# Gated linear mixing, convolution feed-forward, then latent softmax attention with output projection

A Trainium2 kernel in raw Bass, and a series of changes to it. Each change is traced through the code, then its result is given.

The kernel writes one program per engine and orders them with semaphores alone. The sync engine loads 131 weight units into `wstage`, and the pool engine splits each into `wh` and `wl` in a ring of slots, released to the tensor engine by `w_split` and handed back by `unit_done`. Matmuls add high and low products in PSUM, and the scalar and vector engines form the high and low parts of the activations. In the attention, eight heads run in two groups of 512 queries each: scores, softmax with its row maximum, transposes into `pth` and `ptl`, then value matmuls into `bank(6)`. The vector engine multiplies `bank(6)` by a gate held in `rstd[:, 0:HT]`, puts the product in `rstd[:, HT:T]` and posts `og_ready`; the scalar engine stores it to `heads` and posts `head_out`.

## The inputs

The reference program's inputs, by name, type and shape:

~~~text
x: float32 [1, 1024, 1024]
norm_mix_pre: float32 [1, 1024]
norm_mix_post: float32 [1, 1024]
norm_ffn_pre: float32 [1, 1024]
norm_ffn_post: float32 [1, 1024]
w_in: float32 [1, 1024, 3104]
conv_a: float32 [1, 3, 512]
gate_up_fwd: float32 [1, 16, 256]
gate_bias_fwd: float32 [1, 256]
gate_up_bwd: float32 [1, 16, 256]
gate_bias_bwd: float32 [1, 256]
gla_head_norm: float32 [1, 128]
w_out: float32 [1, 1024, 1024]
w_up: float32 [1, 1024, 5632]
conv_ffn: float32 [1, 3, 5632]
w_down: float32 [1, 2816, 1024]
l0_norm_2: float32 [1024]
l0_w_in_2: float32 [1024, 1728]
l0_q_norm_2: float32 [384]
l0_w_uq_2: float32 [384, 1536]
l0_kv_norm_2: float32 [256]
l0_w_ukv_2: float32 [256, 2048]
l0_w_out_2: float32 [1024, 1024]
l1_norm_2: float32 [1024]
l1_w_in_2: float32 [1024, 4096]
l1_conv_w_2: float32 [3, 3072]
l1_conv_b_2: float32 [3072]
l1_filt_w1_2: float32 [33, 64]
l1_filt_b1_2: float32 [64]
l1_filt_w2_2: float32 [64, 64]
l1_filt_b2_2: float32 [64]
l1_filt_w3_2: float32 [64, 64]
l1_filt_b3_2: float32 [64]
l1_filt_w4_2: float32 [64, 4096]
l1_filt_freq_2: float32 [64]
l1_filt_bias_2: float32 [2, 1024]
l1_w_out_2: float32 [1024, 1024]
final_norm_2: float32 [1024]
~~~

## The kernel

This version passes the check below. Parts that the changes do not touch are left out, as marked.

~~~python
from contextlib import ExitStack
import concourse.bass as bass
from concourse import mybir
ACT = mybir.ActivationFunctionType
ALU = mybir.AluOpType
AX = mybir.AxisListType
F32 = mybir.dt.float32
F32R = mybir.dt.float32r
U8 = mybir.dt.uint8
P = 128
T = 1024
HT = 512
D = 1024
KT = D // P
TT = T // P
FF = 2816
FT = FF // P
HEADS = 4
CH = 64
NCH = T // CH
DMA = 16
EPS = 1e-6
MH = 8
ROPE = 64
QR, KVR = 384, 256
QT, KVT = QR // P, KVR // P
CT = QT + KVT
SOFT = (P + ROPE) ** -0.5
RING = 3
STG = 2
U_CONV = 13
U_OUT = 25
U_FF = 33
U_LOOP = U_FF + 4
U_L0 = 99
U_ATT = 113
U_LAST = 123
NU = 131
C_PRE, C_POST, C_FPRE, C_FPOST, C_L0, C_FIN = (KT * n for n in range(6))
C_CN = 6 * KT
C_HN = C_CN + CT
C_BIAS = C_HN + 1
C_CA = C_BIAS + HEADS
C_CF = C_CA + 12
NC = C_CF + 6 * FT
def block_kernel(nc, xT, w_units, cols, w_gate, cos_t, sin_t, ident_t, mask_t, outT):
    ctx = ExitStack()
    with ctx:
        def sem(name):
            return ctx.enter_context(nc.semaphore(name))
        def sb(name, shape, dt=F32):
            return ctx.enter_context(nc.sbuf_tensor(name, shape, dt))
        def over(*tensors):
            with ExitStack() as s:
                return [s.enter_context(nc.sbuf_tensor(*t)) for t in tensors]
        mix = nc.dram_tensor("mix", (12 * P, T), F32, kind="Internal").ap()
        resid1 = nc.dram_tensor("resid1", (KT, P, T), F32, kind="Internal").ap()
        resid2 = nc.dram_tensor("resid2", (KT, P, T), F32, kind="Internal").ap()
        gates = nc.dram_tensor("gates", (MH, P, T), F32, kind="Internal").ap()
        heads = nc.dram_tensor("heads", (MH, P, T), F32, kind="Internal").ap()
# ... lines 61 to 63 left out
        epsc = sb("epsc", [P, 1])
        mask = sb("mask", [P, 2, HT], U8)
        wstage = sb("wstage", [P, STG, 8, P])
        wh = sb("wh", [P, RING, 8, P], F32R)
        wl = sb("wl", [P, RING, 8, P], F32R)
        rstd = sb("rstd", [P, T])
        root = sb("root", [P, T])
        sq = sb("sq", [P, 2, T])
        stat = sb("stat", [P, 8, 4])
        stat2 = sb("stat2", [P, 1])
        xin, = over(("xin", [P, KT, T], F32))
        spill, sgo, gc, gb, conv, prod = over(
            ("spill", [P, 3, T], F32), ("sgo", [P, T], F32), ("gc", [P, T], F32), ("gb", [P, T], F32),
            ("conv", [P, T], F32), ("prod", [P, T + 2], F32))
        qd, kd, vt, _s, scf, scb, ty, qk1 = over(
            ("qd", [P, T], F32), ("kd", [P, T], F32), ("vt", [P, T], F32), ("pad1", [P, T], F32),
            ("scf", [P, HT], F32), ("scb", [P, HT], F32), ("ty", [P, T], F32), ("qk1", [P, 2, T], F32))
        yo, = over(("yo", [P, KT, T], F32))
        ch, gspill = over(("ch", [P, CT, T], F32R), ("gspill", [P, 3, T], F32))
# ... lines 83 to 111 left out
        psum = ctx.enter_context(nc.psum_tensor("psum", [P, 8, HT], F32))
        def bank(n):
            return psum[:, n, :]
        def slot(n):
            return psum[:, 2 * n:2 * n + 2, :].rearrange("p a b -> p (a b)")
        def chunk_kv(c):
            q = c // 2
            return bank(4 + 2 * (c % 2) + q // 4)[:, q % 4 * P:q % 4 * P + P]
        w_loaded = [sem(f"w_loaded{i}") for i in range(STG)]
        w_high, w_split = sem("w_high"), sem("w_split")
        unit_done = sem("unit_done")
        const_in, x_in = sem("const_in"), [sem(f"x_in{k}") for k in range(KT)]
        ones_set, m01_set, pad_set = sem("ones_set"), sem("m01_set"), sem("pad_set")
        mask_set = sem("mask_set")
        h_hi, h_lo, sq_ready, sq_used = sem("h_hi"), sem("h_lo"), sem("sq_ready"), sem("sq_used")
        root_ready, rstd_ready, evac = sem("root_ready"), sem("rstd_ready"), sem("evac")
        go_silu, spilled = sem("go_silu"), [sem(f"spilled{j}") for j in range(3)]
        gate_done, gate_fn, la_ready, cum_ready = sem("gate_done"), sem("gate_fn"), sem("la_ready"), sem("cum_ready")
        prod_ready, conv_mid, conv_sum = sem("prod_ready"), sem("conv_mid"), sem("conv_sum")
        ya_hi, ya_lo = sem("ya_hi"), sem("ya_lo")
        q_in, k_in, v_in, g_in = sem("q_in"), sem("k_in"), sem("v_in"), sem("g_in")
        exp_qk, to_last, exp_last, prep_done = sem("exp_qk"), sem("to_last"), sem("exp_last"), sem("prep_done")
        kt_done, vt_done, kot_ready, vv_ready = sem("kt_done"), sem("vt_done"), sem("kot_ready"), sem("vv_ready")
# ... lines 135 to 157 left out
        def _(sync):
            def load(u, s, reuse):
                if reuse is not None:
                    sync.wait_ge(w_split, reuse)
                sync.dma_start(wstage[:, s], w_units[u]).then_inc(w_loaded[s], DMA)
            for u in range(STG):
                load(u, u, None)
            main = (U_ATT - STG) // STG
            with sync.Fori(0, main) as i:
                for j in range(STG):
                    load(i * STG + STG + j, j, i * STG + 1 + j)
            for u in range(STG + main * STG, NU):
                load(u, u % STG, u - STG + 1)
        @block.gpsimd
        def _(pool):
            pool.memset(ones[:, :], 1.0)
            pool.memset(epsc[:, :], EPS).then_inc(ones_set, 1)
            pool.memset(m01[:, :], 1.0).then_inc(m01_set, 1)
            pool.wait_ge(m01_set, 1)
            chunks = m01[:, :].rearrange("p (n c) -> p n c", c=CH)
            pool.memset(chunks[0:CH, :, 0:1], 0.0).then_inc(m01_set, 1)
            pool.wait_ge(m01_set, 2)
            pool.memset(chunks[CH:P, :, CH - 1:CH], 0.0).then_inc(m01_set, 1)
            pool.wait_ge(m01_set, 3)
            def split(u, s, slot_, loaded, used):
                pool.wait_ge(w_loaded[s], loaded)
                if used is not None:
                    pool.wait_ge(unit_done, used)
                pool.tensor_tensor(wh[:, slot_], wstage[:, s], ones[:, :].unsqueeze(1).to_broadcast([P, 8, P]),
                                   ALU.mult).then_inc(w_high, 1)
                pool.wait_ge(w_high, u + 1)
                pool.tensor_tensor(wl[:, slot_], wstage[:, s], wh[:, slot_].bitcast(F32),
                                   ALU.subtract).then_inc(w_split, 1)
            for u in range(6):
                split(u, u % STG, u % RING, DMA * (u // STG + 1), u - RING + 1 if u >= RING else None)
            main = U_ATT // 6
            with pool.Fori(1, main) as i:
                for j in range(6):
                    split(i * 6 + j, j % STG, j % RING, i * (3 * DMA) + DMA * (j // STG + 1),
                          i * 6 + (j - RING + 1))
            for u in range(6 * main, U_ATT):
                split(u, u % STG, u % RING, DMA * (u // STG + 1), u - RING + 1)
            for u in range(U_ATT, U_LAST):
                split(u, u % STG, 1 if (u - U_ATT) % 5 == 0 else 0, DMA * (u // STG + 1), u)
            for u in range(U_LAST, NU):
                split(u, u % STG, u % RING, DMA * (u // STG + 1), max(U_LAST, u - RING + 1))
        @block.tensor
        def _(pe):
            SPLIT = ((wh, 0), (wh, 1), (wl, 0))
            def products(out, wslot, b, x, xk, start, stop):
                for n, (w, part) in enumerate(SPLIT):
                    for half in range(2):
                        t = slice(half * HT, half * HT + HT)
                        mm = pe.matmul(out[:, t], w[:, wslot, b, :], x[part][:, xk, t],
                                       start=start and n == 0, stop=stop and n == 2)
                return mm
            def unit(out, wslot, x):
                for k in range(KT):
                    mm = products(out, wslot, k, x, k, k == 0, k == KT - 1)
                mm.then_inc(unit_done, 1)
            def first_unit(wslot, n):
                for k in range(KT):
                    pe.wait_ge(h_lo, n * KT + k + 1)
                    mm = products(slot(0), wslot, k, (hh, hl), k, k == 0, k == KT - 1)
                    if k == KT - 1:
                        mm.then_inc(unit_done, 1)
                    pe.wait_ge(sq_ready, n * KT + k + 1)
                    sums(slot(3), sq[:, k % 2, :], k == 0, k == KT - 1).then_inc(sq_used, 1)
            def sums(out, x, start=True, stop=True):
                for half in range(2):
                    t = slice(half * HT, half * HT + HT)
                    mm = pe.matmul(out[:, t], ones[:, :], x[:, t], start=start, stop=stop)
                return mm
            H = (hh, hl)
# ... lines 232 to 234 left out
            def spilled_units(i):
                for j in range(3):
                    pe.wait_ge(w_split, i * 3 + (j + 2))
                    if isinstance(i, int):
                        if j == 2:
                            pe.wait_ge(evac, 1)
                    else:
                        pe.wait_ge(evac, i * 3 + (j - 1))
                    unit(slot((1 + j) % 3), (1 + j) % 3, H)
            spilled_units(0)
            with pe.Fori(1, 4) as i:
                spilled_units(i)
            pe.wait_ge(const_in, 4 * DMA)
            for g in range(HEADS):
                pe.wait_ge(evac, 11 + g)
# ... lines 250 to 306 left out
            Y = [((yah, yal), k) for k in range(4)] + [((ybh, ybl), k) for k in range(4)]
            def out_unit(m, wslot, pslot):
                pe.wait_ge(w_split, m + (U_OUT + 1))
                if not isinstance(m, int):
                    pe.wait_ge(evac, m + 27)
                for k, (x, xk) in enumerate(Y):
                    if isinstance(m, int) and m == 0:
                        if k == 0:
                            pe.wait_ge(ya_lo, 4)
                        if k >= 4:
                            pe.wait_ge(yb_lo, k - 3)
                    mm = products(slot(pslot), wslot, k, x, xk, k == 0, k == KT - 1)
                mm.then_inc(unit_done, 1)
# ... lines 320 to 334 left out
                    pe.wait_ge(up_evac, j - 1)
                unit(slot(j % 2), (U_FF + j) % RING, H)
            def down(base, buf, groups, wslot=(U_LOOP + 4) % RING):
                pe.wait_ge(w_split, base + 2)
                pe.wait_ge(a_lo, groups * 2 + 2)
                for m in range(KT):
                    if not isinstance(groups, int) or groups or m >= 2:
                        pe.wait_ge(down_evac, groups * KT + (m - 1))
                    for kk in range(2):
                        mm = products(slot(2 + m % 2), (wslot + kk) % RING, m, (ah, al), 2 * buf + kk,
                                      kk == 0, kk == 1)
                    if m < KT - 1:
                        mm.then_inc(down_done, 1)
                    else:
                        mm.then_inc(unit_done, 2)
            def ff_group(i, d, first):
                base = i * 12 + (U_LOOP + 6 * d)
                for j in range(4):
                    pe.wait_ge(w_split, base + (j + 1))
                    pe.wait_ge(up_evac, i * 8 + (4 * (1 + d) + j - 1))
                    unit(slot(j % 2), (U_LOOP + j) % RING, H)
                if first:
                    pe.wait_ge(root_ready, 3)
                down(base + 4, d % 2, i * 2 + d)
            ff_group(0, 0, True)
            ff_group(0, 1, False)
            with pe.Fori(1, 5) as i:
                ff_group(i, 0, False)
                ff_group(i, 1, False)
            down(U_LOOP + 60, 0, 10, (U_LOOP + 60) % RING)
            pe.wait_ge(acc_step, 16)
            sums(slot(3), root[:, :]).then_inc(sum_done, 1)
            pe.wait_ge(w_split, U_L0 + 1)
            pe.wait_ge(up_evac, 44)
            pe.wait_ge(root_ready, 4)
            first_unit(0, 2)
            for j in range(1, 6):
                pe.wait_ge(w_split, U_L0 + j + 1)
                if j >= 3:
                    pe.wait_ge(evac, 37 + j - 2)
                unit(slot(j % 3), j % RING, H)
            def gate_unit(m, r):
                pe.wait_ge(w_split, m + (U_L0 + 7))
                pe.wait_ge(evac, m + 41)
                unit(slot(r), r, H)
# ... lines 380 to 393 left out
            def project(out, b0, tiles, t):
                for n, k in enumerate(tiles):
                    for m, (w, x) in enumerate(((wh, ch), (wh, cl), (wl, ch))):
                        mm = pe.matmul(out, w[:, 0, b0 + n, :], x[:, k, t], start=n == 0 and m == 0,
                                       stop=n == len(tiles) - 1 and m == 2)
                return mm
            def attend(g, hd):
                def scores(n):
                    q = slice(n * P, (n + 1) * P)
                    pe.wait_ge(s_exp, hd * 8 + (4 * g + n - 1)) if ready(g, n) else None
                    for half in range(2):
                        t = slice(half * HT, half * HT + HT)
                        for m, (a, b) in enumerate(((qnh, knh), (qnh, knl), (qnl, knh), (qps, kph), (qps, kpl))):
                            mm = pe.matmul(slot(n % 2)[:, t], a[:, g, q], b[:, t], start=m == 0, stop=m == 4)
                    mm.then_inc(s_done, 1)
                def turn(n):
                    pe.wait_ge(p_ready, hd * 8 + (4 * g + n + 1))
                    if g or n:
                        pe.wait_ge(pt_lo, hd * 8 + (4 * g + n))
                    for k in range(TT):
                        mm = pe.transpose(slot(2)[:, k * P:(k + 1) * P], pp[:, n % 2, k * P:(k + 1) * P], idn[:, :])
                    mm.then_inc(t_done, 1)
                def ready(g, n):
                    return g > 0 or n >= 2
                pe.wait_ge(qn_lo, hd * 2 + (g + 1))
                pe.wait_ge(qp_lo, hd * 2 + (g + 1))
                scores(0)
                scores(1)
                if g == 0:
                    t = slice(HT, T)
                    project(bank(7), 0, range(QT), t).then_inc(qn_done, 1)
                    pe.wait_ge(qn_lo, hd * 2 + 2)
                    project(bank(7), QT, range(QT), t).then_inc(qp_done, 1)
                for n in range(2, 4):
                    turn(n - 2)
                    scores(n)
                turn(2)
                turn(3)
                pe.wait_ge(pt_lo, hd * 8 + (4 * g + 4))
                pe.wait_ge(vc_ready, hd + 1)
                if g:
                    pe.wait_ge(og_ready, hd * 2 + (g + 1))
                for k in range(TT):
                    for m, (w, x) in enumerate(((vch, pth), (vch, ptl), (vcl, pth))):
                        mm = pe.matmul(bank(6), w[:, k, :], x[:, k, :], start=k == 0 and m == 0,
                                       stop=k == TT - 1 and m == 2)
                mm.then_inc(pv_done, 1)
            with pe.Fori(0, 2) as part:
                pe.wait_ge(w_split, part * 5 + (U_ATT + 1))
                for n in range(TT):
                    if n >= 4:
# ... lines 445 to 454 left out
                with pe.Fori(0, 4) as h4:
# ... lines 456 to 458 left out
                    for half in range(2):
                        t = slice(half * HT, half * HT + HT)
                        project(bank(half), 2 * QT, (QT, QT + 1), t).then_inc(k_done, 1)
                    t = slice(0, HT)
                    project(bank(2), 0, range(QT), t).then_inc(qn_done, 1)
                    project(bank(3), QT, range(QT), t).then_inc(qp_done, 1)
                    pe.wait_ge(k_lo, hd * 2 + 2)
                    attend(0, hd)
                    attend(1, hd)
                    pe.wait_ge(og_ready, hd * 2 + 3)
                    pe.matmul(bank(7)[:, 0:P], idn[:, :], ones[:, :], start=True, stop=True).then_inc(unit_done, 1)
            for m in range(KT):
                pe.wait_ge(w_split, U_LAST + m + 1)
                if m >= 3:
                    pe.wait_ge(evac, 51 + m - 2)
                for k in range(KT):
                    if m == 0:
                        pe.wait_ge(ol_ready, k + 1)
                    mm = products(slot(m % 3), (U_LAST + m) % RING, k, (oh, ol), k, k == 0, k == KT - 1)
                mm.then_inc(unit_done, 1)
            pe.wait_ge(facc_step, KT)
            sums(slot(3), root[:, :]).then_inc(sum_done, 1)
        @block.scalar
        def _(act):
            act.dma_start(col[:, :], cols).then_inc(const_in, DMA)
            for k in range(KT):
                act.dma_start(xin[:, k, :], xT[k]).then_inc(x_in[k], DMA)
            act.dma_start(wg[:, :, :], w_gate).then_inc(const_in, DMA)
            act.dma_start(idn[:, :], ident_t).then_inc(const_in, DMA)
            act.dma_start(rstd[:, 0:2 * P], mask_t).then_inc(const_in, DMA)
            def high_and_square(src, gain, n, k):
                act.activation(hh[:, k, :], src, ACT.Copy, scale=col[:, gain + k:gain + k + 1]).then_inc(h_hi, 1)
                if n * KT + k >= 2:
                    act.wait_ge(sq_used, n * KT + k - 1)
                act.activation(sq[:, k % 2, :], src, ACT.Square).then_inc(sq_ready, 1)
            def take_root(out, src, count, done, signal):
                act.activation(out, src, ACT.Sqrt, bias=epsc[:, :], scale=1.0 / count).then_inc(signal, 1)
            act.wait_ge(const_in, 4 * DMA)
            for k in range(KT):
                act.wait_ge(x_in[k], DMA)
# ... lines 499 to 502 left out
            def spills(i):
                for j in range(3):
                    act.wait_ge(evac, i * 3 + (j + 2))
                    if j == 2:
                        act.activation(spill[:, j, :], spill[:, j, :], ACT.Silu).then_inc(go_silu, 1)
                        act.wait_ge(go_silu, i + 1)
                    act.dma_start(mix[bass.ds(i * (3 * P) + j * P, P), :], spill[:, j, :]).then_inc(spilled[j], DMA)
# ... lines 510 to 522 left out
            def load_qk(h):
                for way in range(2):
                    rows = slice(CH * way, CH * way + CH)
                    for dst, base, s in ((qd, 0, q_in), (kd, 2, k_in)):
                        r = (base + h // 2) * 3 * P + h % 2 * CH
                        act.dma_start(dst[rows, :], mix[r:r + CH, :]).then_inc(s, DMA)
            def load_v(h):
                act.dma_start(vt[:, :], mix[(3 * h + 1) * P:(3 * h + 2) * P, :]).then_inc(v_in, DMA)
            def load_go(h):
                act.dma_start(sgo[:, :], mix[(3 * h + 2) * P:(3 * h + 3) * P, :]).then_inc(g_in, DMA)
            for s in spilled:
                act.wait_ge(s, 4 * DMA)
            load_qk(0)
            load_v(0)
            load_go(0)
            with act.Fori(0, 4) as j:
                act.wait_ge(prod_ready, j + 1)
                act.activation(conv[:, :], prod[:, 1:T + 1], ACT.Copy,
                               scale=col[:, bass.ds(j * 3 + (C_CA + 1), 1)]).then_inc(conv_mid, 1)
                act.wait_ge(conv_sum, j * 3 + 3)
                act.activation(yah[:, j, :], conv[:, :], ACT.Copy).then_inc(ya_hi, 1)
            def decays(h):
                act.wait_ge(cum_ready, 2 * h + 2)
                if h:
                    act.wait_ge(prep_done, h)
                else:
                    act.wait_ge(unit_done, U_OUT)
# ... lines 550 to 558 left out
            for h in range(HEADS):
                act.wait_ge(kt_done, h + 1)
                if h:
                    act.wait_ge(kv_done, h)
                act.activation(kot[:, :], slot(0), ACT.Copy).then_inc(kot_ready, 1)
                act.wait_ge(vt_done, h + 1)
                if h:
                    act.wait_ge(o_done, h)
                act.activation(vv[:, :], slot(1), ACT.Copy).then_inc(vv_ready, 1)
                if h + 1 < HEADS:
                    act.wait_ge(prep_done, h + 1)
# ... lines 570 to 576 left out
                act.wait_ge(o_norm, 3 * h + 3)
                act.activation(ybh[:, h, :], ty[:, :], ACT.Copy).then_inc(yb_hi, 1)
                if h + 1 < HEADS:
                    load_go(h + 1)
            for k in range(2):
                act.dma_start(xr[:, k, :], xT[k]).then_inc(xr_in[k], DMA)
            def out_tile(m, b):
                act.wait_ge(unit_done, m + (U_OUT + 1))
                act.activation(yo[:, m, :], slot((b + 1) % 3), ACT.Copy)
                if not isinstance(m, int) or m >= 2:
                    act.wait_ge(acc_step, m - 1)
                act.activation(sq[:, b % 2, :], slot((b + 1) % 3), ACT.Square).then_inc(evac, 1)
# ... lines 589 to 603 left out
            def ff_pair(p, b, first):
                for s in range(2):
                    act.wait_ge(up_evac, p * 2 + (s + 1))
                    if not first:
                        act.wait_ge(a_lo if s else a_mul, p)
                    act.activation(cc[:, s, :], uu[:, s, 1:T + 1], ACT.Copy,
                                   scale=col[:, bass.ds(p * 6 + (C_CF + 3 * s + 1), 1)]).then_inc(tap_mid, 1)
# ... lines 611 to 613 left out
                act.wait_ge(a_mul, p + 1)
                act.activation(ah[:, b, :], cc[:, 1, :], ACT.Copy).then_inc(a_hi, 1)
            ff_pair(0, 0, True)
            ff_pair(1, 1, False)
            def ff_group(i, d, first):
                for j in range(2):
                    if not first:
                        act.wait_ge(unit_done, i * 12 + (U_LOOP + 6 * d - 6 + 0))
                    ff_pair(i * 4 + (2 * (1 + d) + j), 2 * ((1 + d) % 2) + j, False)
            ff_group(0, 0, True)
# ... lines 624 to 640 left out
            act.wait_ge(kp_sum, 1)
            act.activation(kph[:, :], root[:, :], ACT.Copy).then_inc(kp_hi, 1)
            for n in range(CT):
                act.wait_ge(evac, 39 + n)
# ... lines 645 to 647 left out
            def gate_tile(m, r):
                act.wait_ge(evac, m + 44)
                act.activation(gspill[:, r, :], gspill[:, r, :], ACT.Silu).then_inc(gate_silu, 1)
                act.wait_ge(gate_silu, m + 1)
                act.dma_start(gates[m], gspill[:, r, :]).then_inc(gate_out[r], DMA)
            for n in range(2):
# ... lines 654 to 658 left out
                for k in (range(QT), range(QT, CT))[n]:
                    act.wait_ge(c_norm, k + 1)
                    if k == 0:
                        act.wait_ge(res_out, 2 * KT * DMA)
                    act.activation(ch[:, k, :], cq[:, k, :], ACT.Copy).then_inc(c_hi, 1)
            for m in range(KT):
                gate_tile(m, m % 3)
            for j, s in enumerate(gate_out):
                act.wait_ge(s, (3, 3, 2)[j] * DMA)
            def high(dst, src, done, count, signal):
                act.wait_ge(done, count)
                act.activation(dst, src, ACT.Copy).then_inc(signal, 1)
            act.activation(stat2[:, :], epsc[:, :], ACT.Copy).then_inc(head_out, DMA)
            def softmax_half(g, hd):
                for n in range(4):
                    c = hd * 8 + (4 * g + n)
                    b = n % 2
                    act.wait_ge(s_bias, c + 1)
                    if g or n >= 2:
                        act.wait_ge(t_done, c - 1)
                    act.activation(pp[:, b, :], slot(b), ACT.Exp, bias=stat[:, b, 1:2], scale=SOFT,
                                   accum_out=stat[:, b, 2:3]).then_inc(s_exp, 1)
                    if g == 0 and n == 1:
                        high(qnh[:, 1, :], bank(7), qn_done, hd * 2 + 2, qn_hi)
                        act.wait_ge(qp_sum, hd * 2 + 2)
                        act.activation(qps[:, 1, :], sq[:, 0, 0:HT], ACT.Copy).then_inc(qp_hi, 1)
                    if n >= 1:
                        turned(c - 1, n - 1, g)
                turned(hd * 8 + (4 * g + 3), 3, g)
            def turned(c, n, g):
                act.wait_ge(t_done, c + 1)
                act.activation(pth[:, :, n * P:(n + 1) * P], slot(2).rearrange("p (k q) -> p k q", k=TT),
                               ACT.Copy).then_inc(pt_hi, 1)
            with act.Fori(0, 2) as part:
                for n in range(TT):
                    if n < TT - 1:
                        act.wait_ge(v_done, part * 7 + (n + 1))
                    else:
                        act.wait_ge(unit_done, part * 5 + (U_ATT + 1))
                    act.activation(vh[:, n, :], bank(n % 4), ACT.Copy).then_inc(v_hi, 1)
                with act.Fori(0, 4) as h4:
                    hd = part * 4 + h4
                    for half in range(2):
                        t = slice(half * HT, half * HT + HT)
                        high(knh[:, t], bank(half), k_done, hd * 2 + (half + 1), k_hi)
                    high(qnh[:, 0, :], bank(2), qn_done, hd * 2 + 1, qn_hi)
                    act.wait_ge(qp_sum, hd * 2 + 1)
                    act.activation(qps[:, 0, :], sq[:, 0, 0:HT], ACT.Copy).then_inc(qp_hi, 1)
                    for g in range(2):
                        act.wait_ge(og_ready, hd * 2 + (g + 1))
                        t = slice(g * HT, g * HT + HT)
                        act.dma_start(rstd[:, 0:HT], gates[hd, :, t]).then_inc(gate_in, DMA)
                        softmax_half(g, hd)
                        act.wait_ge(og_ready, hd * 2 + (g + 2))
                        act.dma_start(heads[hd, :, t], rstd[:, HT:T]).then_inc(head_out, DMA)
            act.wait_ge(head_out, (2 * MH + 1) * DMA)
            for k in range(2):
                act.dma_start(xr[:, k, :], resid2[k]).then_inc(xr_in[k], DMA)
            for k in range(2):
                act.dma_start(sq[:, k, :], heads[k]).then_inc(o_in[k], DMA)
            act.wait_ge(pv_done, 2 * MH)
            for k in range(KT):
                act.wait_ge(o_in[k % 2], DMA * (k // 2 + 1))
                act.activation(oh[:, k, :], sq[:, k % 2, :], ACT.Copy).then_inc(oh_ready, 1)
                act.wait_ge(ol_ready, k + 1)
                if k + 2 < KT:
# ... lines 725 to 739 left out
        def _(dve):
            f32 = lambda ap: ap.bitcast(F32)
            def inverse(n):
                dve.wait_ge(root_ready, n)
                dve.reciprocal(rstd[:, :], root[:, :]).then_inc(rstd_ready, 1)
                dve.wait_ge(rstd_ready, n)
            def low_of(src, gain, n, k):
                dve.wait_ge(h_hi, n * KT + k + 1)
                dve.scalar_tensor_tensor(hl[:, k, :], src, col[:, gain + k:gain + k + 1], f32(hh[:, k, :]),
                                         ALU.mult, ALU.subtract).then_inc(h_lo, 1)
            def scaled(out, src, signal):
                dve.tensor_tensor(out, src, rstd[0:out.shape[0], :], ALU.mult).then_inc(signal, 1)
            for k in range(KT):
                low_of(xin[:, k, :], C_PRE, 0, k)
            dve.wait_ge(const_in, 4 * DMA)
            for n in range(4):
                dve.tensor_copy(mask[:, :, n * P:(n + 1) * P],
                                rstd[:, 0:2 * P].rearrange("p (a b) -> p a b", a=2)).then_inc(mask_set, 1)
            dve.wait_ge(mask_set, 4)
            inverse(1)
            dve.wait_ge(unit_done, 1)
            scaled(lr[:, :], slot(0)[0:32, :], evac)
            dve.memset(prod[:, 0:1], 0.0)
            dve.memset(prod[:, T + 1:T + 2], 0.0).then_inc(pad_set, 1)
            def spills(i):
                for j in range(3):
                    dve.wait_ge(unit_done, i * 3 + (j + 2))
                    if not isinstance(i, int):
                        dve.wait_ge(spilled[j], i * DMA)
                    scaled(spill[:, j, :], slot((1 + j) % 3), evac)
# ... lines 770 to 786 left out
            with dve.Fori(0, 4) as j:
# ... lines 788 to 792 left out
                dve.wait_ge(evac, j * 3 + 19)
                dve.tensor_tensor(prod[:, 1:T + 1], prod[:, 1:T + 1], gc[:, :], ALU.mult).then_inc(prod_ready, 1)
                dve.wait_ge(prod_ready, j + 1)
                dve.wait_ge(conv_mid, j + 1)
# ... lines 797 to 804 left out
                dve.wait_ge(conv_sum, j * 3 + 2)
                dve.tensor_tensor(conv[:, :], conv[:, :], gb[:, :], ALU.mult).then_inc(conv_sum, 1)
                dve.wait_ge(ya_hi, j + 1)
                dve.tensor_tensor(yal[:, j, :], conv[:, :], f32(yah[:, j, :]), ALU.subtract).then_inc(ya_lo, 1)
            dve.memset(scf[:, :], 0.0)
            dve.memset(scb[:, :], 0.0)
# ... lines 811 to 813 left out
            def prepare(h):
# ... lines 815 to 829 left out
                if h:
                    dve.wait_ge(kt_done, h)
                dve.tensor_tensor(ko[:, :], kd[:, :], e3[:, :], ALU.mult).then_inc(prep_done, 1)
            prepare(0)
            for h in range(HEADS):
                for s in range(2):
# ... lines 836 to 838 left out
                    dve.copy_predicated(scf[:, :], mask[:, 0, :], bank(2))
                    dve.copy_predicated(scb[:, :], mask[:, 1, :], bank(3)).then_inc(sc_masked, 1)
                    dve.wait_ge(sc_masked, 2 * h + s + 1)
                    if h:
# ... lines 843 to 856 left out
                dve.wait_ge(oroot, h + 1)
                dve.reciprocal(rstd[:, :], root[:, :]).then_inc(o_norm, 1)
                dve.wait_ge(o_norm, 3 * h + 1)
                dve.tensor_tensor(ty[:, :], slot(0), rstd[:, :], ALU.mult).then_inc(o_norm, 1)
                dve.wait_ge(o_norm, 3 * h + 2)
                dve.wait_ge(g_in, DMA * (h + 1))
                dve.scalar_tensor_tensor(ty[:, :], ty[:, :], col[:, C_HN:C_HN + 1], sgo[:, :], ALU.mult,
                                         ALU.mult).then_inc(o_norm, 1)
                dve.wait_ge(yb_hi, h + 1)
                dve.tensor_tensor(ybl[:, h, :], ty[:, :], f32(ybh[:, h, :]), ALU.subtract).then_inc(yb_lo, 1)
            def add_squares(out, src, m, signal, count):
                if m == 0:
                    dve.tensor_copy(out, src).then_inc(signal, 1)
                else:
                    dve.wait_ge(signal, count)
                    dve.tensor_tensor(out, out, src, ALU.add).then_inc(signal, 1)
# ... lines 873 to 915 left out
            def down(base, groups):
                for m in range(KT):
                    if m < KT - 1:
                        dve.wait_ge(down_done, groups * 7 + (m + 1))
                    else:
                        dve.wait_ge(unit_done, base + 2)
                    dve.tensor_tensor(yo[:, m, :], yo[:, m, :], slot(2 + m % 2), ALU.add).then_inc(down_evac, 1)
            def ff_group(i, d):
                base = i * 12 + (U_LOOP + 6 * d)
                for j in range(2):
                    ff_pair(i * 4 + (2 * (1 + d) + j), 2 * ((1 + d) % 2) + j, base + 2 * j)
                down(base + 4, i * 2 + d)
# ... lines 928 to 940 left out
            def rotate(src, t, cosv, sinv, out, tmp, parts, signal, count):
                dve.tensor_tensor(out, src, cosv, ALU.mult).then_inc(parts, 1)
                for r in range(4):
                    a, b = 32 * r, 32 * (r ^ 1)
                    ins = dve.tensor_tensor(tmp[b:b + 32, :], src[a:a + 32, :], sinv[a:a + 32, :], ALU.mult)
                ins.then_inc(parts, 1)
                dve.wait_ge(parts, count)
                dve.tensor_tensor(out, out, tmp, ALU.add).then_inc(signal, 1)
# ... lines 949 to 967 left out
            def gate_tile(m):
                dve.wait_ge(unit_done, U_L0 + 7 + m)
                if m >= 3:
                    dve.wait_ge(gate_out[m % 3], DMA * (m // 3))
                scaled(gspill[:, m % 3, :], slot(m % 3), evac)
            dve.wait_ge(res_out, 2 * KT * DMA)
            for n in range(2):
# ... lines 975 to 978 left out
                for k in (range(QT), range(QT, CT))[n]:
                    dve.scalar_tensor_tensor(cq[:, k, :], cq[:, k, :], col[:, C_CN + k:C_CN + k + 1],
                                             root[:, :], ALU.mult, ALU.mult).then_inc(c_norm, 1)
                    dve.wait_ge(c_hi, k + 1)
                    dve.tensor_tensor(cl[:, k, :], cq[:, k, :], f32(ch[:, k, :]), ALU.subtract).then_inc(c_lo, 1)
            for m in range(2, KT):
                gate_tile(m)
            def low(dst, src, high_, count, wait, signal):
                dve.wait_ge(wait, count)
                dve.tensor_tensor(dst, src, f32(high_), ALU.subtract).then_inc(signal, 1)
            def rotated(g, hd, bk, t):
                c = hd * 2 + (g + 1)
                dve.wait_ge(qp_done, c)
                rotate(bank(bk), None, cost[:, t], sint[:, t], sq[:, 0, 0:HT], sq[:, 1, 0:HT], qp_part,
                       qp_sum, hd * 4 + (2 * g + 2))
                dve.wait_ge(qp_hi, c)
                dve.tensor_tensor(qps[CH:P, g, :], sq[CH:P, 0, 0:HT], f32(qps[CH:P, g, :]),
                                  ALU.subtract).then_inc(qp_lo, 1)
            def attend(g, hd):
                def turned(n):
                    low(ptl[:, :, n * P:(n + 1) * P], slot(2).rearrange("p (k q) -> p k q", k=TT),
                        pth[:, :, n * P:(n + 1) * P], hd * 8 + (4 * g + n + 1), pt_hi, pt_lo)
                for n in range(4):
                    c = hd * 8 + (4 * g + n)
                    b = n % 2
                    dve.wait_ge(s_done, c + 1)
                    dve.reduce_max(stat[:, b, 0:1], slot(b), AX.X).then_inc(s_max, 1)
                    dve.wait_ge(s_max, c + 1)
                    dve.tensor_scalar(stat[:, b, 1:2], stat[:, b, 0:1], -SOFT, None, ALU.mult).then_inc(s_bias, 1)
                    if n == 1 and g == 0:
                        low(qnl[:, 1, :], bank(7), qnh[:, 1, :], hd * 2 + 2, qn_hi, qn_lo)
                        rotated(1, hd, 7, slice(HT, T))
                    if n >= 1:
                        pass
                    dve.wait_ge(s_exp, c + 1)
                    dve.reciprocal(stat[:, b, 3:4], stat[:, b, 2:3]).then_inc(s_inv, 1)
                    dve.wait_ge(s_inv, c + 1)
                    dve.tensor_scalar(pp[:, b, :], pp[:, b, :], stat[:, b, 3:4], None, ALU.mult).then_inc(p_ready, 1)
                    if n >= 1:
                        turned(n - 1)
                turned(3)
                dve.wait_ge(pv_done, hd * 2 + (g + 1))
                dve.wait_ge(gate_in, hd * (2 * DMA) + DMA * (g + 1))
                dve.wait_ge(head_out, hd * (2 * DMA) + DMA * (g + 1))
                dve.tensor_tensor(rstd[:, HT:T], bank(6), rstd[:, 0:HT], ALU.mult).then_inc(og_ready, 1)
            dve.memset(stat[:, :, :], 0.0).then_inc(og_ready, 1)
            with dve.Fori(0, 2) as part:
                for n in range(TT):
                    low(vl[:, n, :], bank(n % 4), vh[:, n, :], part * 8 + (n + 1), v_hi, v_lo)
                with dve.Fori(0, 4) as h4:
                    hd = part * 4 + h4
                    dve.wait_ge(v_lo, part * 8 + 8)
                    dve.tensor_copy(vch[:, :, :], f32(vh[:, :, bass.ds(h4 * P, P)]))
                    dve.tensor_copy(vcl[:, :, :], f32(vl[:, :, bass.ds(h4 * P, P)])).then_inc(vc_ready, 1)
                    for half in range(2):
# ... lines 1034 to 1050 left out
            for k in range(KT):
                dve.scalar_tensor_tensor(yo[:, k, :], yo[:, k, :], col[:, C_FIN + k:C_FIN + k + 1], rstd[:, :],
                                         ALU.mult, ALU.mult).then_inc(fin_ready, 1)
def _units(np, inputs):
    def up(w, cols):
        return w[:, cols].reshape(KT, P, P).transpose(1, 0, 2)
    def blocks(parts):
        return np.stack(parts, 1)
# ... lines 1059 to 1072 left out
    def ups(g):
        return [up(wu, r(c + P * p, c + P * p + P)) for p in (2 * g, 2 * g + 1) for c in (0, FF)]
    def downs(g):
        return [wd[P * p:P * p + P].reshape(P, KT, P) for p in (2 * g, 2 * g + 1)]
# ... lines 1077 to 1087 left out
    for part in range(2):
        hs = range(4 * part, 4 * part + 4)
        out += [blocks([ukv[P * kk:P * kk + P, 256 * h + P:256 * h + 256] for kk in range(KVT) for h in hs])]
        for h in hs:
            nope = [uq[P * kk:P * kk + P, 192 * h:192 * h + P] for kk in range(QT)]
            rope = [np.tile(uq[P * kk:P * kk + P, 192 * h + P:192 * h + 192], (1, 2)) for kk in range(QT)]
# ... lines 1094 to 1098 left out
    return np.ascontiguousarray(np.stack(out))
def _columns(np, inputs):
    t = lambda a: a.reshape(-1, P).T
    names = ("norm_mix_pre", "norm_mix_post", "norm_ffn_pre", "norm_ffn_post", "l0_norm_2", "final_norm_2",
# ... lines 1103 to 1108 left out
    return np.ascontiguousarray(np.concatenate(parts, 1))
def _gate_weights(np, inputs):
    w = np.zeros((32, HEADS, P), inputs["gate_up_fwd"].dtype)
    w[0:16, :, 0:CH] = inputs["gate_up_fwd"][0].reshape(16, HEADS, CH)
    w[16:32, :, CH:P] = inputs["gate_up_bwd"][0].reshape(16, HEADS, CH)
    return w
def _tables(np):
    inv = (1.0 / (np.float32(10000.0) ** (np.arange(0, ROPE, 2, dtype=np.float32) / np.float32(ROPE)))).astype(np.float32)
    ang = (np.arange(T, dtype=np.float32)[:, None] * inv[None, :]).astype(np.float32)
    c, s = np.cos(ang).T.astype(np.float32), np.sin(ang).T.astype(np.float32)
    i = np.arange(P)
    same = i[:, None] // CH == i[None, :] // CH
    fwd, bwd = same & (i[:, None] <= i[None, :]), same & (i[:, None] >= i[None, :])
    masks = np.concatenate([fwd, bwd], 1).astype(np.float32)
    return np.concatenate([c] * 4), np.concatenate([s, -s, s, -s]), np.eye(P, dtype=np.float32), masks
def kernel(**inputs):
    import numpy as np
    import concourse.bacc as bacc
    from concourse.bass_utils import run_bass_kernel_spmd
    inputs = {n: np.asarray(a) for n, a in inputs.items()}
    cos_t, sin_t, ident, masks = _tables(np)
    arrays = {
        "xT": np.ascontiguousarray(inputs["x"][0].T.reshape(KT, P, T)),
        "w_units": _units(np, inputs),
        "cols": _columns(np, inputs),
        "w_gate": _gate_weights(np, inputs),
        "cos_t": np.ascontiguousarray(cos_t), "sin_t": np.ascontiguousarray(sin_t),
        "ident_t": ident, "mask_t": np.ascontiguousarray(masks),
    }
    nc = bacc.Bacc("TRN2", target_bir_lowering=False, num_devices=1)
    args = {n: nc.dram_tensor(n, a.shape, mybir.dt.from_np(a.dtype), kind="ExternalInput").ap()
            for n, a in arrays.items()}
    out = nc.dram_tensor("outT", (KT, P, T), F32, kind="ExternalOutput").ap()
    block_kernel(nc, outT=out, **args)
    r = run_bass_kernel_spmd(nc, [arrays], core_ids=[0])
    got = np.asarray(r.results[0]["outT"])
    return np.ascontiguousarray(got.reshape(D, T).T)[None]
~~~

## The check

Each version is built for the chip and then run in the instruction-level simulator with its race detector on. The run must end, and the outputs must be finite and agree with the reference within bounds. A version can fail by a data race (a PSUM bank conflict among them), a semaphore race, a deadlock, NaN or inf, wrong values, a read of memory that it has not written, or a refusal by the build. The simulator fills memory that was never written with NaN and refuses most reads of bytes that still belong to an earlier tile.

## Change 1, to the kernel above

~~~diff
--- before.py
+++ after.py
@@ -341,7 +341,7 @@
                     if not isinstance(groups, int) or groups or m >= 2:
                         pe.wait_ge(down_evac, groups * KT + (m - 1))
                     for kk in range(2):
-                        mm = products(slot(2 + m % 2), (wslot + kk) % RING, m, (ah, al), 2 * buf + kk,
+                        mm = products(slot(2 + m % 2), (U_LOOP + 4 + kk) % RING, m, (ah, al), 2 * buf + kk,
                                       kk == 0, kk == 1)
                     if m < KT - 1:
                         mm.then_inc(down_done, 1)
@@ -361,7 +361,7 @@
             with pe.Fori(1, 5) as i:
                 ff_group(i, 0, False)
                 ff_group(i, 1, False)
-            down(U_LOOP + 60, 0, 10, (U_LOOP + 60) % RING)
+            down(U_LOOP + 60, 0, 10)
             pe.wait_ge(acc_step, 16)
             sums(slot(3), root[:, :]).then_inc(sum_done, 1)
             pe.wait_ge(w_split, U_L0 + 1)
@@ -668,7 +668,6 @@
             def high(dst, src, done, count, signal):
                 act.wait_ge(done, count)
                 act.activation(dst, src, ACT.Copy).then_inc(signal, 1)
-            act.activation(stat2[:, :], epsc[:, :], ACT.Copy).then_inc(head_out, DMA)
             def softmax_half(g, hd):
                 for n in range(4):
                     c = hd * 8 + (4 * g + n)
@@ -686,9 +685,15 @@
                         turned(c - 1, n - 1, g)
                 turned(hd * 8 + (4 * g + 3), 3, g)
             def turned(c, n, g):
+                if n == 0:
+                    if g:
+                        act.wait_ge(pv_done, (c - 4) // 8 * 2 + 1 if isinstance(c, int) else pv_before[0])
+                    else:
+                        act.wait_ge(pv_done, pv_before[0])
                 act.wait_ge(t_done, c + 1)
                 act.activation(pth[:, :, n * P:(n + 1) * P], slot(2).rearrange("p (k q) -> p k q", k=TT),
                                ACT.Copy).then_inc(pt_hi, 1)
+            pv_before = [None]
             with act.Fori(0, 2) as part:
                 for n in range(TT):
                     if n < TT - 1:
@@ -705,7 +710,8 @@
                     act.wait_ge(qp_sum, hd * 2 + 1)
                     act.activation(qps[:, 0, :], sq[:, 0, 0:HT], ACT.Copy).then_inc(qp_hi, 1)
                     for g in range(2):
-                        act.wait_ge(og_ready, hd * 2 + (g + 1))
+                        pv_before[0] = hd * 2 + g
+                        act.wait_ge(og_ready, hd * 2 + g)
                         t = slice(g * HT, g * HT + HT)
                         act.dma_start(rstd[:, 0:HT], gates[hd, :, t]).then_inc(gate_in, DMA)
                         softmax_half(g, hd)
~~~

The change drops the `wslot` argument of the last `down` call, removes the `stat2` activation that added to `head_out`, adds `pv_done` waits in `turned`, and lowers one `og_ready` wait. Two things are to be checked: whether the last `down` reads the `wh` and `wl` slots holding its two units, and whether each `head_out` wait can be met by the increments that remain.

`RING` is 3 and `split` puts a unit u below `U_ATT` in slot u % 3. The last `down` has `base` 97, so its units 97 and 98 lie in slots 1 and 2. `(U_LOOP + 4 + kk) % RING`, with `U_LOOP` 37, gives slot 2 for `kk` 0 and slot 0 for `kk` 1. Slot 0 is where unit 99 goes: the pool writes it once `unit_done` is 97, which `ff_group(4, 1)` has just posted. `pe.wait_ge(w_split, base + 2)` covers 99 splits, units 0 to 98. Nothing orders the pool's write of `wh[:, 0]` against the `kk` 1 read at `m` 0, so the two race. The `kk` 0 read is ordered but takes unit 98 where 97 is due.

`head_out` now grows only by the `heads` stores. At head 0, group 0 the vector engine waits for 16 before raising `og_ready` from 1 to 2, and the store waits for 2. That circle is a second fault, but it lies in the attention, whose matmuls follow this `down` in the queue, so the race comes first.

Verdict: it fails with a data race.

Result: the version failed with a data race.

~~~text
RaceCondition: Single-core race (core 0)
READ(wh) without proper synchronization with prior op WRITE(wh) which is Pool instruction #209, but this READ is only synchronized with Pool instructions through #208.
Prior Instruction I-196 :  PL TensorTensor wait:S[unit_done]>=R[Pool_tmp_172] out=[dt.float32r@wh_set:[[3072, 128], [1, 1024]]] in=[dt.float32@wstage_set+1024:[[2048, 128], [1, 1024]], dt.float32@ones_set:[[128, 128], [0, 8], [1, 128]]] op=AluOpType.mult  update:S[w_high]++1
Current Instruction I-3082 :  PE Matmult out=[dt.float32@psum_set+2048:[[4096, 128], [1, 512]]] in=[dt.float32r@ah_set+1024:[[4096, 128], [1, 512]], dt.float32r@wh_set:[[3072, 128], [1, 128]]] start_tensor_calc=False stop_tensor_calc=False tile_size=(128, 128) tile_position=(0, 0) 
~~~

## Change 2, to the kernel above

~~~diff
--- before.py
+++ after.py
@@ -70,7 +70,6 @@
         root = sb("root", [P, T])
         sq = sb("sq", [P, 2, T])
         stat = sb("stat", [P, 8, 4])
-        stat2 = sb("stat2", [P, 1])
         xin, = over(("xin", [P, KT, T], F32))
         spill, sgo, gc, gb, conv, prod = over(
             ("spill", [P, 3, T], F32), ("sgo", [P, T], F32), ("gc", [P, T], F32), ("gb", [P, T], F32),
@@ -432,7 +431,7 @@
                 pe.wait_ge(pt_lo, hd * 8 + (4 * g + 4))
                 pe.wait_ge(vc_ready, hd + 1)
                 if g:
-                    pe.wait_ge(og_ready, hd * 2 + (g + 1))
+                    pe.wait_ge(og_ready, hd * 2 + g)
                 for k in range(TT):
                     for m, (w, x) in enumerate(((vch, pth), (vch, ptl), (vcl, pth))):
                         mm = pe.matmul(bank(6), w[:, k, :], x[:, k, :], start=k == 0 and m == 0,
@@ -465,7 +464,7 @@
                     pe.wait_ge(k_lo, hd * 2 + 2)
                     attend(0, hd)
                     attend(1, hd)
-                    pe.wait_ge(og_ready, hd * 2 + 3)
+                    pe.wait_ge(og_ready, hd * 2 + 2)
                     pe.matmul(bank(7)[:, 0:P], idn[:, :], ones[:, :], start=True, stop=True).then_inc(unit_done, 1)
             for m in range(KT):
                 pe.wait_ge(w_split, U_LAST + m + 1)
@@ -537,6 +536,7 @@
             load_go(0)
             with act.Fori(0, 4) as j:
                 act.wait_ge(prod_ready, j + 1)
+                act.wait_ge(ya_lo, j)
                 act.activation(conv[:, :], prod[:, 1:T + 1], ACT.Copy,
                                scale=col[:, bass.ds(j * 3 + (C_CA + 1), 1)]).then_inc(conv_mid, 1)
                 act.wait_ge(conv_sum, j * 3 + 3)
@@ -668,7 +668,6 @@
             def high(dst, src, done, count, signal):
                 act.wait_ge(done, count)
                 act.activation(dst, src, ACT.Copy).then_inc(signal, 1)
-            act.activation(stat2[:, :], epsc[:, :], ACT.Copy).then_inc(head_out, DMA)
             def softmax_half(g, hd):
                 for n in range(4):
                     c = hd * 8 + (4 * g + n)
@@ -686,9 +685,15 @@
                         turned(c - 1, n - 1, g)
                 turned(hd * 8 + (4 * g + 3), 3, g)
             def turned(c, n, g):
+                if n == 0:
+                    if g:
+                        act.wait_ge(pv_done, (c - 4) // 8 * 2 + 1 if isinstance(c, int) else pv_before[0])
+                    else:
+                        act.wait_ge(pv_done, pv_before[0])
                 act.wait_ge(t_done, c + 1)
                 act.activation(pth[:, :, n * P:(n + 1) * P], slot(2).rearrange("p (k q) -> p k q", k=TT),
                                ACT.Copy).then_inc(pt_hi, 1)
+            pv_before = [None]
             with act.Fori(0, 2) as part:
                 for n in range(TT):
                     if n < TT - 1:
@@ -705,13 +710,14 @@
                     act.wait_ge(qp_sum, hd * 2 + 1)
                     act.activation(qps[:, 0, :], sq[:, 0, 0:HT], ACT.Copy).then_inc(qp_hi, 1)
                     for g in range(2):
-                        act.wait_ge(og_ready, hd * 2 + (g + 1))
+                        pv_before[0] = hd * 2 + g
+                        act.wait_ge(og_ready, hd * 2 + g)
                         t = slice(g * HT, g * HT + HT)
                         act.dma_start(rstd[:, 0:HT], gates[hd, :, t]).then_inc(gate_in, DMA)
                         softmax_half(g, hd)
-                        act.wait_ge(og_ready, hd * 2 + (g + 2))
+                        act.wait_ge(og_ready, hd * 2 + (g + 1))
                         act.dma_start(heads[hd, :, t], rstd[:, HT:T]).then_inc(head_out, DMA)
-            act.wait_ge(head_out, (2 * MH + 1) * DMA)
+            act.wait_ge(head_out, 2 * MH * DMA)
             for k in range(2):
                 act.dma_start(xr[:, k, :], resid2[k]).then_inc(xr_in[k], DMA)
             for k in range(2):
@@ -1019,9 +1025,11 @@
                 turned(3)
                 dve.wait_ge(pv_done, hd * 2 + (g + 1))
                 dve.wait_ge(gate_in, hd * (2 * DMA) + DMA * (g + 1))
-                dve.wait_ge(head_out, hd * (2 * DMA) + DMA * (g + 1))
+                if g:
+                    dve.wait_ge(head_out, hd * (2 * DMA) + DMA)
+                else:
+                    dve.wait_ge(head_out, hd * (2 * DMA))
                 dve.tensor_tensor(rstd[:, HT:T], bank(6), rstd[:, 0:HT], ALU.mult).then_inc(og_ready, 1)
-            dve.memset(stat[:, :, :], 0.0).then_inc(og_ready, 1)
             with dve.Fori(0, 2) as part:
                 for n in range(TT):
                     low(vl[:, n, :], bank(n % 4), vh[:, n, :], part * 8 + (n + 1), v_hi, v_lo)
~~~

The change removes the initial increments of `og_ready` and `head_out`, renumbers waits on them, and adds `ya_lo` waits before `conv` is written and `pv_done` waits before `pth` is written. Two things are to be checked: whether each renumbered `og_ready` wait names an event that can precede it, and whether `rstd[:, HT:T]` is rewritten only after the `heads` DMA has read it.

With the `stat` memset gone, `og_ready` grows only at the product into `rstd[:, HT:T]`, and group (hd, g) brings it to 2·hd + g + 1. The tensor engine's 2·hd + 1 names the first group's product, whose matmuls are finished; its 2·hd + 2 names the second's, whose matmuls stand ahead of that wait. The gate load waits for 2·hd + g, the previous product, and the store for 2·hd + g + 1, its own. At (0, 0) the load waits for 0, but the scalar engine has passed `act.wait_ge(evac, m + 44)` for `m` 7, behind the `scaled` reads of `rstd`. No wait needs what it holds back.

Each store adds 16. The product of (hd, g) waits for 16·(2·hd + g), every earlier store, and the next store is issued only after that product, so one is in flight. The Trainium skill's page "DMA: Bandwidth & Descriptors" says the full 16 means the data landed. The final wait, 256, is 16 stores. The added `ya_lo` and `pv_done` counts belong to the preceding iteration or group.

Verdict: it passes the check.

Result: the version passed the check.

## Change 3, on top of change 2

~~~diff
--- before.py
+++ after.py
@@ -121,7 +121,6 @@
         unit_done = sem("unit_done")
         const_in, x_in = sem("const_in"), [sem(f"x_in{k}") for k in range(KT)]
         ones_set, m01_set, pad_set = sem("ones_set"), sem("m01_set"), sem("pad_set")
-        mask_set = sem("mask_set")
         h_hi, h_lo, sq_ready, sq_used = sem("h_hi"), sem("h_lo"), sem("sq_ready"), sem("sq_used")
         root_ready, rstd_ready, evac = sem("root_ready"), sem("rstd_ready"), sem("evac")
         go_silu, spilled = sem("go_silu"), [sem(f"spilled{j}") for j in range(3)]
@@ -182,8 +181,7 @@
                 pool.wait_ge(w_loaded[s], loaded)
                 if used is not None:
                     pool.wait_ge(unit_done, used)
-                pool.tensor_tensor(wh[:, slot_], wstage[:, s], ones[:, :].unsqueeze(1).to_broadcast([P, 8, P]),
-                                   ALU.mult).then_inc(w_high, 1)
+                pool.tensor_scalar(wh[:, slot_], wstage[:, s], 1.0, 1.0, ALU.mult, ALU.mult).then_inc(w_high, 1)
                 pool.wait_ge(w_high, u + 1)
                 pool.tensor_tensor(wl[:, slot_], wstage[:, s], wh[:, slot_].bitcast(F32),
                                    ALU.subtract).then_inc(w_split, 1)
@@ -477,6 +475,9 @@
                 mm.then_inc(unit_done, 1)
             pe.wait_ge(facc_step, KT)
             sums(slot(3), root[:, :]).then_inc(sum_done, 1)
+        def chunk_kv(c):
+            q = c // 2
+            return bank(4 + 2 * (c % 2) + q // 4)[:, q % 4 * P:q % 4 * P + P]
         @block.scalar
         def _(act):
             act.dma_start(col[:, :], cols).then_inc(const_in, DMA)
@@ -484,7 +485,7 @@
                 act.dma_start(xin[:, k, :], xT[k]).then_inc(x_in[k], DMA)
             act.dma_start(wg[:, :, :], w_gate).then_inc(const_in, DMA)
             act.dma_start(idn[:, :], ident_t).then_inc(const_in, DMA)
-            act.dma_start(rstd[:, 0:2 * P], mask_t).then_inc(const_in, DMA)
+            act.dma_start(mask[:, :, :], mask_t).then_inc(const_in, DMA)
             def high_and_square(src, gain, n, k):
                 act.activation(hh[:, k, :], src, ACT.Copy, scale=col[:, gain + k:gain + k + 1]).then_inc(h_hi, 1)
                 if n * KT + k >= 2:
@@ -757,11 +758,6 @@
                 dve.tensor_tensor(out, src, rstd[0:out.shape[0], :], ALU.mult).then_inc(signal, 1)
             for k in range(KT):
                 low_of(xin[:, k, :], C_PRE, 0, k)
-            dve.wait_ge(const_in, 4 * DMA)
-            for n in range(4):
-                dve.tensor_copy(mask[:, :, n * P:(n + 1) * P],
-                                rstd[:, 0:2 * P].rearrange("p (a b) -> p a b", a=2)).then_inc(mask_set, 1)
-            dve.wait_ge(mask_set, 4)
             inverse(1)
             dve.wait_ge(unit_done, 1)
             scaled(lr[:, :], slot(0)[0:32, :], evac)
@@ -1127,7 +1123,7 @@
     i = np.arange(P)
     same = i[:, None] // CH == i[None, :] // CH
     fwd, bwd = same & (i[:, None] <= i[None, :]), same & (i[:, None] >= i[None, :])
-    masks = np.concatenate([fwd, bwd], 1).astype(np.float32)
+    masks = np.stack([np.tile(m, (1, 4)) for m in (fwd, bwd)], 1).astype(np.uint8)
     return np.concatenate([c] * 4), np.concatenate([s, -s, s, -s]), np.eye(P, dtype=np.float32), masks
 def kernel(**inputs):
     import numpy as np
~~~

The change loads `mask` by DMA from a host-built uint8 table, drops the staging copies and `mask_set`, repeats `chunk_kv`, and forms `wh` with `tensor_scalar`. Two things are to be checked: whether `mask` has landed, in the layout its readers expect, before `copy_predicated` reads it, and whether the new instruction leaves in `wh` the high part that `wl` and the matmuls need.

`mask` is [128, 2, 512] uint8. `np.stack` of two tiled 128 × 512 arrays on axis 1 gives the same shape and dtype, `fwd` at index 0 and `bwd` at index 1, each repeated four times, as the four copies laid them out. The load is still the fourth increment of `const_in`, so `4 * DMA` includes it. On the scalar queue no activation stands before `act.wait_ge(const_in, 4 * DMA)`, and `high_and_square` posts `h_hi` after it. The vector engine's first `low_of` waits for `h_hi`, so every later instruction on its queue, `copy_predicated` included, starts with `mask` landed. `rstd` is first written by `inverse(1)`, and nothing needs its staged masks now.

`tensor_scalar` multiplies `wstage[:, s]` by 1.0 twice, which changes no value, and writes the same `F32R` slot that the multiplication by `ones` wrote. After `pool.wait_ge(w_high, u + 1)`, `wl` is `wstage` minus what `wh` really holds, so the pair stands for the weight as it did before. The second `chunk_kv` has the first one's body.

Verdict: it passes the check.

Result: the version passed the check.

## Change 4, on top of change 2

~~~diff
--- before.py
+++ after.py
@@ -685,11 +685,6 @@
                         turned(c - 1, n - 1, g)
                 turned(hd * 8 + (4 * g + 3), 3, g)
             def turned(c, n, g):
-                if n == 0:
-                    if g:
-                        act.wait_ge(pv_done, (c - 4) // 8 * 2 + 1 if isinstance(c, int) else pv_before[0])
-                    else:
-                        act.wait_ge(pv_done, pv_before[0])
                 act.wait_ge(t_done, c + 1)
                 act.activation(pth[:, :, n * P:(n + 1) * P], slot(2).rearrange("p (k q) -> p k q", k=TT),
                                ACT.Copy).then_inc(pt_hi, 1)
~~~

The change removes the `pv_done` waits from the scalar engine's `turned`, leaving only its `t_done` wait before the copy into `pth`. Two things are to be checked: whether every write of `pth` follows the last matmul that reads the previous group's `pth`, and whether the `og_ready` wait at `hd * 2 + g` implies the needed `pv_done` count across heads as well as groups.

`pth` is written by the scalar engine in `turned`, four 128-query pieces per group, and read by the value matmuls, the last of which carries `.then_inc(pv_done, 1)`. The Trainium skill's page "TensorE: Matmul & The Clock Gate" states that matmuls complete in program order, so that increment means all reads of the group are over. Before `softmax_half(g, hd)` the scalar engine executes `act.wait_ge(og_ready, hd * 2 + g)`, and all four `turned` calls of the group come later on the same queue.

`og_ready` rises once per group. Increment number 2·hd + g is the product of the preceding group, and the vector engine issues it behind `dve.wait_ge(pv_done, hd * 2 + (g + 1))`, which for that group is 2·hd + g. So the `og_ready` wait implies exactly the count the removed lines asked for. For g 1 the preceding group is the same head's first; for g 0 it is the second group of head hd − 1. At (0, 0) both counts are 0 and no value matmul has run. The vector engine's own reads of `pth` for `ptl` precede that product too.

Verdict: it passes the check.

Result: the version passed the check.

## Change 5, on top of change 2

~~~diff
--- before.py
+++ after.py
@@ -431,7 +431,7 @@
                 pe.wait_ge(pt_lo, hd * 8 + (4 * g + 4))
                 pe.wait_ge(vc_ready, hd + 1)
                 if g:
-                    pe.wait_ge(og_ready, hd * 2 + g)
+                    pe.wait_ge(og_ready, hd * 2 + (g + 1))
                 for k in range(TT):
                     for m, (w, x) in enumerate(((vch, pth), (vch, ptl), (vcl, pth))):
                         mm = pe.matmul(bank(6), w[:, k, :], x[:, k, :], start=k == 0 and m == 0,
~~~

The change raises the tensor engine's `og_ready` wait before the second group's value matmuls from `hd * 2 + g` to `hd * 2 + (g + 1)`. Two things are to be checked: whether `og_ready` can reach that count before those matmuls increment `pv_done`, and whether `bank(6)` is overwritten only after the vector engine has read the first group's result.

In the version it starts from, `og_ready` has one source: the vector engine's product into `rstd[:, HT:T]`, once per group, with no increment beforehand. At head 0 the first group brings it to 1. The raised wait, with `hd` 0 and `g` 1, asks for 2. The second increment is the second group's own product, which stands behind `dve.wait_ge(pv_done, hd * 2 + (g + 1))`, here 2. `pv_done` is 1, from the first group, and its second increment is on the last value matmul behind the raised wait.

The circle closes in two steps: the tensor engine waits for `og_ready` 2, and the vector engine waits for `pv_done` 2 before posting it. The scalar engine stops as well, since its store of the second group also waits for `og_ready` 2, and the closing matmul that would post `unit_done` for the pool is never reached. `bank(6)` is not the trouble: `og_ready` 1 already marks the product that read the first group's result there. The kernel stops in its first head.

Verdict: it deadlocks.

Result: the version deadlocked.

~~~text
DeadlockException: Deadlock detected!
simulate(): machine quiescent with 42 timeline(s) still parked — deadlock:
  core 0 I-256: parked on SemWait { wait: SyncWait { sync_type: semaphore, id: 104, ant_name: Some("unit_done"), wait_mode: sem_ge_imm, wait_value: Some(115), wait_reg: None }, receive_overhead_ns: 35 }
  core 0 I-258: parked on DeviceAcquire { device: Engine { engine: Pool, component: WAIT_STAGE }, role: OTHER, parts: DeviceParts { mask: 65535, mode: 0 } }
  core 0 I-260: parked on DeviceAcquire { device: Engine { engine: Pool, component: WAIT_STAGE }, role: OTHER, parts: DeviceParts { mask: 65535, mode: 0 } }
  core 0 I-4158: parked on DeviceAcquire { device: Engine { engine: PE, component: WAIT_STAGE }, role: OTHER, parts: DeviceParts { mask: 65535, mode: 0 } }
[cut]
~~~

## Change 6, to the kernel above

~~~diff
--- before.py
+++ after.py
@@ -432,7 +432,7 @@
                 pe.wait_ge(pt_lo, hd * 8 + (4 * g + 4))
                 pe.wait_ge(vc_ready, hd + 1)
                 if g:
-                    pe.wait_ge(og_ready, hd * 2 + (g + 1))
+                    pe.wait_ge(og_ready, hd * 2 + g)
                 for k in range(TT):
                     for m, (w, x) in enumerate(((vch, pth), (vch, ptl), (vcl, pth))):
                         mm = pe.matmul(bank(6), w[:, k, :], x[:, k, :], start=k == 0 and m == 0,
@@ -465,7 +465,7 @@
                     pe.wait_ge(k_lo, hd * 2 + 2)
                     attend(0, hd)
                     attend(1, hd)
-                    pe.wait_ge(og_ready, hd * 2 + 3)
+                    pe.wait_ge(og_ready, hd * 2 + 2)
                     pe.matmul(bank(7)[:, 0:P], idn[:, :], ones[:, :], start=True, stop=True).then_inc(unit_done, 1)
             for m in range(KT):
                 pe.wait_ge(w_split, U_LAST + m + 1)
~~~

The change lowers two `og_ready` waits on the tensor engine by one, before the second group's value matmuls and before the matmul into `bank(7)` that ends each head. Two things are to be checked: whether `bank(6)` is overwritten only after the vector engine has read the previous result, and whether the earlier `bank(7)` matmul and its `unit_done` increment come after all uses they release.

The `stat` memset makes `og_ready` 1 and the product of (hd, g) makes it 2·hd + g + 2, so the lowered wait, 2·hd + 1, shows only the earlier heads' products. The preceding `pe.wait_ge(pt_lo, hd * 8 + (4 * g + 4))` asks for hd·8 + 8 at g 1. That `ptl` piece waits for `pt_hi` hd·8 + 8 from the scalar engine, which entered the second group only after `og_ready` 2·hd + 2, the first group's read of `bank(6)`. For the next head's first group, the copies behind its `pt_lo` follow `og_ready` 2·hd + 3, the second product.

`bank(7)` is read by `high(qnh[:, 1, :]`, by `low(qnl[:, 1, :]` and by `rotated(1, hd, 7`. `attend(1, hd)` opens by waiting for `qn_lo` and `qp_lo` at hd·2 + 2, behind all three. The `unit_done` increment lets the pool overwrite a weight slot; every `project` of the head stands earlier in the queue, and matmuls complete in program order (the Trainium skill, "TensorE: Matmul & The Clock Gate").

Verdict: it passes the check.

Result: the version passed the check.

## Change 7, on top of change 6

~~~diff
--- before.py
+++ after.py
@@ -432,7 +432,7 @@
                 pe.wait_ge(pt_lo, hd * 8 + (4 * g + 4))
                 pe.wait_ge(vc_ready, hd + 1)
                 if g:
-                    pe.wait_ge(og_ready, hd * 2 + g)
+                    pe.wait_ge(og_ready, hd * 2 + (g + 1))
                 for k in range(TT):
                     for m, (w, x) in enumerate(((vch, pth), (vch, ptl), (vcl, pth))):
                         mm = pe.matmul(bank(6), w[:, k, :], x[:, k, :], start=k == 0 and m == 0,
~~~

The change raises the `og_ready` wait before the second group's value matmuls to `hd * 2 + (g + 1)`, leaving the wait at the head's end at `hd * 2 + 2`. Two things are to be checked: whether `og_ready`, counting the `stat` memset, reaches the raised value before those matmuls must run, and whether the head's closing matmul into `bank(7)` follows every pending read of that bank.

`og_ready` gets 1 from the `stat` memset, and the product of (hd, g) brings it to 2·hd + g + 2. At g 1 the raised wait asks for 2·hd + 2, the first group's product. That product waits for `pv_done` 2·hd + 1, posted by `attend(0, hd)`; for `gate_in` 32·hd + 16, whose load was issued at `og_ready` 2·hd + 1; and for `head_out` 32·hd + 16, which is the `stat2` activation's 16 plus 2·hd earlier stores. None of these depends on the second group's value matmuls, so the count arrives, and it shows that `bank(6)` has been read.

The closing wait is the same 2·hd + 2, already met. The reads of `bank(7)` are the `qnh` copy, the `qnl` subtraction and the products in `rotated(1, hd, 7`; the tensor engine passed `qn_lo` and `qp_lo` at hd·2 + 2 on entering `attend(1, hd)`, after all of them. `bank(6)` is next written in the following head's first group, behind a `pt_lo` whose scalar copies follow `og_ready` 2·hd + 3, this head's second product.

Verdict: it passes the check.

Result: the version passed the check.
